# A change to a kernel

A Trainium2 kernel in raw Bass. Each change is traced through the code before it is run; then its result is given, and at the end why.

## The inputs

From the reference program:

~~~python
D_MODEL = 1024
BATCH = 1
SEQ = 512
DEPTH = 1
RWKV_HEADS = 8
RWKV_HEAD = 64
RWKV_WIDTH = RWKV_HEADS * RWKV_HEAD
DECAY_LORA = 64
AAA_LORA = 64
GATE_LORA = 128
RWKV_COLS = 3 * RWKV_WIDTH + DECAY_LORA + AAA_LORA + GATE_LORA
RWKV_SPLITS = [RWKV_WIDTH, 2 * RWKV_WIDTH, 3 * RWKV_WIDTH,
               3 * RWKV_WIDTH + DECAY_LORA, 3 * RWKV_WIDTH + DECAY_LORA + AAA_LORA]
DECAY_SCALE = 0.606531
LN_X_EPS = 64e-5
ATT_HEADS = 8
ATT_HEAD = 64
ATT_WIDTH = ATT_HEADS * ATT_HEAD
ATT_COLS = 3 * ATT_WIDTH
MOBA_BLOCK = 256
MOBA_TOPK = 3
Q_BLOCK = 128
ROPE_THETA = 10000.0
GATE_COLS = 2 * D_MODEL
IN_COLS = RWKV_COLS + ATT_COLS + GATE_COLS
N_GROUPS = 4
EXPERTS_PER_GROUP = 8
N_EXPERTS = N_GROUPS * EXPERTS_PER_GROUP
EXPERT_TOPK = 2
D_EXPERT = D_MODEL // 2
NORM_EPS = 1e-6
NEG_INF = -1e30
kernel_name = 'hybrid_rwkv7_moba_hmoe'
~~~

The reference program's inputs, by name, type and shape:

~~~text
x: float32 [1, 512, 1024]
c: float32 [1, 1024]
w_ada: float32 [1, 1024, 6144]
b_ada: float32 [1, 6144]
ln1_g: float32 [1, 1024]
ln2_g: float32 [1, 1024]
w_in: float32 [1, 1024, 5376]
mu_shift: float32 [1, 1792]
w0: float32 [1, 512]
w_lora_up: float32 [1, 64, 512]
a0: float32 [1, 512]
a_lora_up: float32 [1, 64, 512]
g_lora_up: float32 [1, 128, 512]
k_k: float32 [1, 512]
k_a: float32 [1, 512]
r_k: float32 [1, 8, 64]
lnx_g: float32 [1, 512]
lnx_b: float32 [1, 512]
q_norm_g: float32 [1, 64]
k_norm_g: float32 [1, 64]
w_br_rwkv: float32 [1, 512, 1024]
w_br_moba: float32 [1, 512, 1024]
w_out: float32 [1, 1024, 1024]
w_rg: float32 [1, 1024, 4]
b_rg: float32 [1, 4]
w_re: float32 [1, 1024, 32]
b_re: float32 [1, 32]
w1: float32 [1, 32, 1024, 512]
w3: float32 [1, 32, 1024, 512]
w2: float32 [1, 32, 512, 1024]
~~~

## The kernel

This version passes the check below. Parts that the changes do not touch are left out, as marked.

~~~python
import numpy as np
import concourse.bass as bass
from concourse import mybir
from contextlib import ExitStack
P = 128
SEQ, D = 512, 1024
TT = SEQ // P
KT = D // P
HD = 64
HEADS = 8
W = HEADS * HD
CT = W // P
RW_COLS, ATT_COLS = 3 * W + 256, 3 * W
CH = 64
NCH = SEQ // CH
DECAY = 0.606531
LN_X_EPS, NORM_EPS = 64e-5, 1e-6
NEXP, GROUPS, EPG = 32, 4, 8
# ... lines 19 to 42 left out
    half = HD // 2
# ... lines 44 to 57 left out
    at, cols = {}, 0
    for k, v in parts.items():
        at[k] = (cols, v.shape[1])
# ... lines 61 to 66 left out
def hybrid_layer(nc, A, out):
# ... lines 68 to 71 left out
    with ctx:
        def sem(name):
            return ctx.enter_context(nc.semaphore(name))
# ... lines 75 to 91 left out
        banks = [ctx.enter_context(nc.psum_tensor(f"banks{i}", [P, 2, 512], f32)) for i in range(4)]
        bank = [banks[i // 2][:, i % 2, :] for i in range(8)]
        def const(name, parts=P):
            at, n = CONST_AT[name]
            return consts[0:parts, at:at + n]
# ... lines 97 to 102 left out
        zr, ahat = zr_all[:, 0:14, :], zr_all[:, 14:14 + CT, :]
# ... lines 104 to 107 left out
        small = sb("small", [P, 64])
        eps_x, eps2 = small[:, 60:61], small[:, 58:59]
# ... lines 110 to 115 left out
        one = small[:, 59:60]
# ... lines 117 to 124 left out
        row_heads = small[:, 56:57]
# ... lines 126 to 129 left out
        decay_end = sb("decay_end", [P, CT, NCH])
        decay_end2 = sb("decay_end2", [P, TT, HEADS])
        flat = ring[:, :, :, :].rearrange("p s k n -> p (s k n)")
        def group_part(k, at, n, heads=4):
            return flat[:, 3072 * k + at:3072 * k + at + n].rearrange("p (h n) -> p h n", h=heads)
        NG = 4
        FORMS = [flat[:, 3072 * k:3072 * k + 1280].rearrange("p (f h n) -> p f h n", f=5, h=4) for k in range(NG)]
        RB, KR, TT_, AK, BT = range(5)
        INV, INVT, PP, XX = ([group_part(k, at, 256) for k in range(NG)] for at in (1280, 1536, 1792, 2048))
        WU, HH = ([group_part(k, at, n) for k in range(NG)] for at, n in ((2304, 512), (2816, 256)))
# ... lines 140 to 145 stand in the diff
        rms_qk = zr[:, 12, 192:256]
        stat = zr[:, 12, 256:320]
        qT, kT = (tokm[:, i, :, :, :].rearrange("p c a b -> p c (a b)") for i in range(2))
        PROB = [flat[:, at:at + 1024].rearrange("p (o n) -> p o n", o=2) for at in (4096, 5120, 0)]
        PROBT = [flat[:, 6144 + 1024 * b:7168 + 1024 * b].rearrange("p (o n) -> p o n", o=2) for b in range(2)]
        pair_masks = zr[:, 12, 320:448].bitcast(bf16)
        ident_bf, mask_bf = pair_masks[:, 0:P], pair_masks[:, P:2 * P]
        rsum = zr[:, 13, 0:2 * P].rearrange("p (b n) -> p b n", b=2)
        NUNIT = HEADS // 2 * TT
# ... lines 155 to 159 left out
        y_squares = ada_buf[:, 1:5, :]
# ... lines 161 to 218 left out
        NOT_LESS, PLACE = (rt2[:, 640 + 128 * i:768 + 128 * i].rearrange("p (t n) -> p t n", n=NEXP) for i in range(2))
# ... lines 220 to 237 left out
        s_gqk, ssq_qk, sqrt_qk, rstd_qk, rope_done = sem("s_gqk"), sem("ssq_qk"), sem("sqrt_qk"), sem("rstd_qk"), sem("rope_done")
# ... lines 239 to 268 left out
        solve_mm, solve_v, solve_a = ([sem(f"{n}{k}") for k in range(NG)] for n in ("solve_mm", "solve_v", "solve_a"))
# ... lines 270 to 277 left out
        chain_mm, chain_v, s_de2, out_y, out_a = sem("chain_mm"), sem("chain_v"), sem("s_de2"), sem("out_y"), sem("out_a")
# ... lines 279 to 359 left out
        def _(sp):
# ... lines 361 to 385 left out
            for i, (src, _, _) in enumerate(items):
# ... lines 387 to 391 left out
                if i == N_BEFORE_MERGE + 2:
                    sp.wait_ge(gn_done, CT)
# ... lines 394 to 478 left out
        MM_EVENTS = ["ab", "t0", "x", "r0", "p1", "n1", "r1", "p2", "n2", "r2", "p3", "n3", "r3", "p4", "n4", "r4", "p5", "m5", "wu", "gh"]
        V_EVENTS = ["me", "mo", "tt", "n0", "p1", "p2", "p3", "p4", "p5", "g", "q"]
        A_EVENTS = ["bt", "x", "r0", "n1", "r1", "n2", "r2", "n3", "r3", "n4", "r4", "m5", "wu", "h"]
        W13_BASE = tuple(2 * len(events) for events in (MM_EVENTS, V_EVENTS, A_EVENTS))
        mm_at = lambda half, e: len(MM_EVENTS) * half + MM_EVENTS.index(e) + 1
# ... lines 484 to 493 left out
        def _(act):
# ... lines 495 to 498 left out
            for t in range(TT):
                act.wait_ge(s_sum[t], 16)
                act.activation(squares[:, t, :], x[:, t, :], ACT.Square,
                               accum_out=small[:, 16 + t:17 + t]).then_inc(first_act, 1)
            act.wait_ge(first_dve, 1)
            act.activation(small[:, 28:32], small[:, 20:24], ACT.Sqrt).then_inc(first_act, 1)
            act.wait_ge(s_vecs, 32)
            act.activation(small[:, 8:8 + KT], c_col, ACT.Silu).then_inc(first_act, 1)
            act.wait_ge(first_turned, 2)
            act.activation(rstd_rows, bank[7][:, :], ACT.Copy).then_inc(first_act, 1)
            def cut_hi(dst, src):
                act.activation(dst, src, ACT.Copy).then_inc(cut_a, 1)
# ... lines 511 to 536 left out
            def scaled(j):
                act.wait_ge(z_mm, j + 1)
                act.activation(zr[:, Z_TILES[j], :], z_bank(j)[:, :], ACT.Copy, scale=mu1[:, Z_TILES[j]:Z_TILES[j] + 1]).then_inc(z_scaled, 1)
            def turn_copy(ct, t):
                act.wait_ge(turn_mm, TT * ct + t + 1)
                act.activation(tokm[:, t, ct, :, :].rearrange("p a b -> p (a b)"), bank[7][:, :], ACT.Copy).then_inc(turn_a, 1)
            def att_copy(g):
                h, t = g // 2, 2 * (g % 2)
                act.wait_ge(att_mm, g + 1)
                act.activation(qkv[:, t:t + 2, 256 * h:256 * h + 256], bank[4 + g % 3][:, :].rearrange("p (t n) -> p t n", t=2), ACT.Copy).then_inc(att_out, 1)
# ... lines 547 to 554 left out
            def squared(ct):
                act.wait_ge(z_shifted, 3 + 3 * ct)
                act.activation(xp[2], zr[:, 4 + ct, :], ACT.Square, scale=col["k_k"][:, ct:ct + 1]).then_inc(prep_a, 1)
            def key_factors(ct):
# ... lines 559 to 562 left out
                act.activation(ahat[:, ct, :], zr[:, 4 + ct, :], ACT.Copy, scale=col["k_k"][:, ct:ct + 1]).then_inc(prep_a, 1)
            def key_norm(ct):
                act.wait_ge(prep_mm, 2 * ct + 1)
                act.activation(xp[2], bank[2][:, :], ACT.Sqrt).then_inc(prep_a, 1)
# ... lines 567 to 639 left out
            def end_keys(half, k):
                sc, g = 2 * half + k // 2, k % 2
                act.activation(FORMS[k][:, BT, :, :].rearrange("p (j o) n -> p j o n", o=2),
                               tokm[:, sc, 2 * g:2 * g + 2, 1, :].rearrange("p j (o n) -> p j o n", o=2), ACT.Copy).then_inc(solve_a[k], 1)
            def solve_copy(half, ev, *groups):
                for k in groups:
                    a_, b_ = bank[2 * k], bank[2 * k + 1]
                    by_head = banks[k][:, :, 128:256].rearrange("p o (a n) -> p o a n", a=2)
                    act.wait_ge(solve_mm[k], mm_at(half, "gh" if ev == "h" else ev))
                    if ev == "wu":
                        src, dst = b_[:, :], WU[k].rearrange("p h n -> p (h n)")
                    elif ev in ("x", "h"):
                        src, dst = b_[:, 0:256], (XX if ev == "x" else HH)[k].rearrange("p h n -> p (h n)")
                    elif ev[0] == "r":
                        src, dst = a_[:, 256:512], INVT[k].rearrange("p h n -> p (h n)")
# ... lines 655 to 689 stand in the diff
                act.activation((qT, kT)[j // 4][:, j % 4, :], bank[QK_BANK[i]][:, :], ACT.Copy, scale=(1.0 if j // 4 else -HD ** -0.5)).then_inc(qk_a, 1)
            def gate_out(ct):
                act.wait_ge(gn_mm, GN_MM[f"gate{ct}"])
                if ct == 3:
                    act.wait_ge(gn_done, 1)
                act.activation(gates[ct], bank[GATE_BANK[ct]][:, :], ACT.Copy).then_inc(gn_a, 1)
            for i in range(3):
                turned_qk(i)
            act.wait_ge(gn_mm, GN_MM["squares"])
            act.activation(gn_rows, bank[3][:, :], ACT.Sqrt, bias=eps_x, scale=1.0 / HD).then_inc(gn_a, 1)
            turned_qk(3)
            act.activation(small[:, 57:58], one, ACT.Exp)
            def exps(u):
# ... lines 703 to 706 left out
                for odd in range(2):
                    act.activation(PROB[u % 3][:, odd, 0:P * (i + 1)], banks[u % 2][:, odd, 0:P * (i + 1)], ACT.Exp, bias=stat[:, at + odd:at + odd + 1],
                                   scale=-1.0, accum_out=stat[:, at + 4 + odd:at + 5 + odd]).then_inc(exp_a, 1)
            def turned_probs(u):
# ... lines 711 to 714 left out
                act.activation(PROBT[u % 2][:, :, 0:n], banks[2][:, :, 0:n], ACT.Copy).then_inc(pt_a, 1)
            def cut_item(n):
# ... lines 717 to 720 left out
                elif free:
# ... lines 722 to 724 left out
            def cut_branch(dst, src):
                act.activation(dst, src, ACT.Copy).then_inc(br_a, 1)
# ... lines 727 to 745 left out
            def ada_copy(n):
                act.wait_ge(ada_mm, n + 5)
                act.activation(mod[:, n - 4, :], bank[4 + n % 4][:, :], ACT.Copy).then_inc(ada_out, 1)
# ... lines 749 to 781 left out
            def turned_h2(t, n):
# ... lines 783 to 785 left out
                act.activation(h2T_high[t] if n else h2T_low[:, :, P * t:P * t + P], h2t_bank(t, n)[:, :].rearrange("p (k n) -> p k n", k=4), ACT.Copy).then_inc(h2t_a, 1)
# ... lines 787 to 789 left out
            def norm_root(t):
                half_square(1, t)
                act.wait_ge(var2, t + 1)
                act.activation(ln_stat[:, 12 + t:13 + t], ln_stat[:, 8 + t:9 + t], ACT.Sqrt, scale=1.0 / D, bias=eps2).then_inc(ssq2, 1)
# ... lines 794 to 816 left out
            def turn_pair(p):
                act.wait_ge(xt_mm, p + 1)
                for half in range(2):
                    act.activation(xT[:, 4 * half:4 * half + 4, :], turned(half), ACT.Copy).then_inc(xt_a, 1)
            turn_pair(0)
            for e in range(NEXP):
# ... lines 823 to 827 left out
                act.activation(hidT[:, :, :].rearrange("p k n -> p (k n)"), bank[4][:, 0:4 * SLOTS], ACT.Copy).then_inc(ht_a, 1)
                if e and e % 2 == 0:
                    if e > 2:
                        act.wait_ge(prod_mm, TT * (e // 2 - 1))
                    for n in range(2):
                        act.wait_ge(y_v, 2 * (e - 1) + n + 1)
                        act.activation(rows_hi[:, 512 * n:512 * n + 512], pair_rows[:, 512 * n:512 * n + 512], ACT.Copy).then_inc(rows_cut_a, 1)
            n_over = act.value_load(passes[0:1, 0:1], min_val=0, max_val=MAXOV)
            with act.If(n_over > 0):
                with act.Fori(0, n_over) as j:
                    act.wait_ge(ov_xt, j + 1)
                    act.activation(xT[:, :, 0:SLOTS], turned_over, ACT.Copy).then_inc(ov_xe, 1)
# ... lines 840 to 842 left out
                    act.activation(hidT[:, :, :].rearrange("p k n -> p (k n)"), bank[4][:, 0:4 * SLOTS], ACT.Copy).then_inc(ov_hte, 1)
        @block.gpsimd
        def _(pool):
            made = [0]
            def seq(ins):
                made[0] += 1
                ins.then_inc(pool_chain, 1)
                pool.wait_ge(pool_chain, made[0])
            turn_buf = ada_buf[:, 0, :]
            pool.wait_ge(prep_done, CT)
            pool.wait_ge(lora_mm, 2 * CT)
# ... lines 854 to 866 left out
            pool.tensor_scalar(ssq, ssq, 1.0 / HD, NORM_EPS, ALU.mult, ALU.add).then_inc(ssq_qk, 1)
            pool.wait_ge(rstd_qk, 1)
            pool.wait_ge(s_gqk, 32)
            for i in range(2 * TT):
# ... lines 871 to 880 left out
                pool.tensor_tensor(q, q, t1, ALU.add).then_inc(rope_done, 1)
# ... lines 882 to 884 left out
            pool.wait_ge(out_a, NCH)
# ... lines 886 to 899 left out
            pool.tensor_tensor(gtmp, L[:, :, 0:GROUPS], stats[0].unsqueeze(2).to_broadcast([P, TT, GROUPS]), ALU.subtract).then_inc(fresh_v, 1)
# ... lines 901 to 923 left out
        def _(dve):
            made = [0]
            def seq(ins):
                made[0] += 1
                ins.then_inc(dve_chain, 1)
# ... lines 929 to 936 left out
            for g in range(4):
                ins = dve.memset(row_heads[32 * g:32 * g + 1, :], 1.0)
# ... lines 939 to 943 left out
            dve.tensor_scalar(small[:, 20:24], small[:, 16:20], 1.0 / D, NORM_EPS, ALU.mult, ALU.add).then_inc(first_dve, 1)
            dve.wait_ge(first_act, ROOTS_AT)
            dve.reciprocal(small[:, 24:28], small[:, 28:32]).then_inc(first_dve, 1)
# ... lines 947 to 950 left out
            def mod1_half(b):
# ... lines 952 to 954 left out
                dve.scalar_tensor_tensor(scale1[:, c], scale1[:, c], 1.0, ln1[:, c], ALU.add, ALU.mult).then_inc(first_dve, 1)
# ... lines 956 to 972 left out
            def modulated_half(half):
                dve.wait_ge(first_dve, 2 + half + 1)
                for k in range(4 * half, 4 * half + 4):
                    if k % 2 == 0:
                        dve.tensor_scalar(hT[:, k + 1, :], hT[:, k + 1, :], scale1[:, k + 1:k + 2], shift1[:, k + 1:k + 2],
                                          ALU.mult, ALU.add).then_inc(turned_dve, 1)
# ... lines 979 to 990 left out
            dve.tensor_scalar(col["k_a1"], col["k_a"], -1.0, 1.0, ALU.mult, ALU.add).then_inc(first_dve, 1)
            dve.tensor_scalar(mu1, mu, -1.0, 1.0, ALU.mult, ALU.add).then_inc(first_dve, 1)
            chunks = lambda ap: ap.rearrange("p (c s) -> p c s", s=CH)
            def shifted(j):
                ct = Z_TILES[j]
                dve.wait_ge(z_scaled, j + 1)
                dve.scalar_tensor_tensor(zr[:, ct, 1:SEQ], z_bank(j)[:, 0:SEQ - 1], mu[:, ct:ct + 1], zr[:, ct, 1:SEQ],
                                         ALU.mult, ALU.add).then_inc(z_shifted, 1)
            def decay_sums(ct):
                dve.wait_ge(prep_a, 9 * ct + 1)
                dve.tensor_tensor_scan(xp[3], const("scan_keep"), xp[0], 0.0, ALU.mult, ALU.add).then_inc(scan_done, 1)
# ... lines 1002 to 1018 left out
            def hats(ct):
                r_, k_, a_ = zr[:, ct, :], zr[:, 4 + ct, :], ahat[:, ct, :]
# ... lines 1021 to 1023 left out
                dve.tensor_tensor(a_, a_, xp[0], ALU.mult).then_inc(eprev_in, 1)
# ... lines 1025 to 1061 left out
            key_direction(3)
            cut_first("att", 1, 0)
            cut_first("att", 1, 1)
            hats(3)
            value_bonus(2)
            ended_forms(3)
            for n in (2, 3):
                cut_first("att", n, 0)
                cut_first("att", n, 1)
            value_bonus(3)
# ... lines 1072 to 1077 stand in the diff
            def f4(ap):
                return ap.rearrange("p (h n) -> p h n", h=4)
            causal = const("causal2").rearrange("p (i n) -> p i n", i=2).unsqueeze(2).to_broadcast([P, 2, 4, CH])
            def masked_forms(half, k):
                dve.wait_ge(solve_mm[k], mm_at(half, "ab"))
                for odd in range(2):
                    dst = FORMS[k][:, 0:4, odd::2, :].rearrange("p (i f) h n -> p i (f h) n", i=2)
# ... lines 1085 to 1111 stand in the diff
                for c in range(2):
                    rows, toks = slice(HD * c, HD * c + HD), slice(P * sc + CH * c, P * sc + CH * c + CH)
                    for odd in range(2):
# ... lines 1115 to 1160 stand in the diff
                dve.reciprocal(gn_inverse[:, c], gn_rows[:, c]).then_inc(gn_v, 1)
            def normed(ct):
                dve.wait_ge(gn_mm, GN_MM[f"spread{ct}"])
                dve.scalar_tensor_tensor(ahat[:, ct, :], ahat[:, ct, :], col["lnx_g"][:, ct:ct + 1], bank[7][:, :], ALU.mult, ALU.mult).then_inc(gn_v, 1)
            def row_max(u):
                at = 8 * (u % 4)
                dve.wait_ge(s_mm, u + 1)
                dve.tensor_reduce(stat[:, at:at + 2], banks[u % 2][:, :, 0:P * (tile_of(u) + 1)], AX.X, ALU.min).then_inc(max_v, 1)
            def normalised(u):
                at, n = 8 * (u % 4), P * (tile_of(u) + 1)
                dve.wait_ge(exp_a, 2 * u + 2)
                seq(dve.reciprocal(stat[:, at + 6:at + 8], stat[:, at + 4:at + 6]))
# ... lines 1173 to 1186 left out
            def cut_branch_weights(b, q):
                c = quarter(q)
                cut_branch(br_lo(b)[:, :, c], slot_view(br_item(b), CT)[:, :, c], br_hi[:, :, c], 8 * b + q + 1)
# ... lines 1190 to 1207 left out
            def ada_piece(q):
# ... lines 1209 to 1214 left out
                dve.scalar_tensor_tensor(mod[:, n, :], ada_buf[:, q % NADA, :], small[:, 8 + k:9 + k], mod[:, n, :], ALU.mult, ALU.add).then_inc(ada_used, 1)
            for j in range(2 * KT):
# ... lines 1217 to 1222 left out
                else:
                    seq(dve.tensor_tensor(msc[j % 2], msc[j % 2], bank[j % 2][:, :], ALU.mult))
                    dve.tensor_tensor(merged[:, ct, :], merged[:, ct, :], msc[j % 2], ALU.add).then_inc(mg_v, 1)
# ... lines 1226 to 1245 left out
            def residual(j):
# ... lines 1247 to 1254 left out
                dve.tensor_tensor(xx, xx, out_sc[:, j % 4, :], ALU.add).then_inc(x2_done, 1)
            def norm2(t):
                dve.wait_ge(ssq2, TT + 2 * t + 1)
                dve.tensor_tensor(ln_stat[:, 8 + t:9 + t], ln_stat[:, t:t + 1], ln_stat[:, 4 + t:5 + t], ALU.add).then_inc(var2, 1)
                dve.wait_ge(ssq2, TT + 2 * t + 2)
                seq(dve.reciprocal(ln_stat[:, 12 + t:13 + t], ln_stat[:, 12 + t:13 + t]))
                for n in range(2):
                    c = slice(512 * n, 512 * n + 512)
                    dve.scalar_tensor_tensor(h2[:, t, c], h2[:, t, c], ln_stat[:, 12 + t:13 + t], shift2[:, c], ALU.mult, ALU.add).then_inc(h2_v, 1)
# ... lines 1264 to 1291 left out
            dve.tensor_scalar(gsel, gsel, -NEG, NEG, ALU.mult, ALU.add).then_inc(picks_v, 1)
# ... lines 1293 to 1295 left out
            def top_two(dst, of):
                for t in range(TT):
                    ins = dve.max(dst[:, t, :], of[:, t, :])
# ... lines 1299 to 1306 left out
            dve.tensor_tensor(PICKS, PLACE, places[:, :, 1:2].to_broadcast([P, TT, NEXP]), ALU.is_ge).then_inc(picks_v, 1)
# ... lines 1308 to 1311 left out
            dve.tensor_tensor(stats[5].unsqueeze(2), tops[:, :, 1:2], tops[:, :, 0:1], ALU.subtract).then_inc(exp_in, 1)
            for k in range(2):
                ins = dve.tensor_tensor(picks[:, k, :, :], PLACE, places[:, :, k:k + 1].to_broadcast([P, TT, NEXP]), ALU.is_equal)
# ... lines 1315 to 1335 left out
            def rows_of(table, at, n, done):
                seq(dve.tensor_scalar(empty[:, 0:n], table[:, 0:n], 0.0, float(BIG_INDEX), ALU.is_equal, ALU.mult))
                dve.scalar_tensor_tensor(slot_rows[:, at:at + n], table[:, 0:n], -1.0, empty[:, 0:n], ALU.add, ALU.add).then_inc(gather_v, 1)
# ... lines 1339 to 1342 left out
            dve.scalar_tensor_tensor(pair_slots[:, :], bank[4][:, 0:NP], -1.0, pair_empty, ALU.add, ALU.add).then_inc(gather_v, 1)
# ... lines 1344 to 1375 left out
            for j in range(MAXOV):
                ins = dve.tensor_scalar(ended[:, j, :], over_to[0:1, :], float(j), None, ALU.is_le)
# ... lines 1378 to 1386 left out
            def add_products(e):
                for q in (2 * e - 6, 2 * e - 5):
                    xx = x[:, q % TT, :].rearrange("p (a n) -> p a n", a=2)
                    dve.wait_ge(prod_mm, q + 1)
                    dve.tensor_tensor(xx, xx, product_banks(q)[:, :, :], ALU.add).then_inc(prod_v, 1)
# ... lines 1392 to 1432 left out
            with dve.If(n_over > 0):
                dve.sem_inc(ov_ready, 1)
                with dve.Fori(0, n_over) as j:
# ... lines 1436 to 1443 left out
                    for i in range(2 * TT):
                        xx = x[:, i // 2, 512 * (i % 2):512 * (i % 2) + 512]
                        ins = dve.tensor_tensor(xx, xx, bank[i][:, :], ALU.add)
                    ins.then_inc(ov_ready, 1)
            for n in range(2):
                for t in range(TT):
                    xx = x[:, t, 512 * n:512 * n + 512]
                    dve.wait_ge(last_mm, TT * n + t + 1)
                    dve.tensor_tensor(xx, xx, bank[TT * n + t][:, :], ALU.add).then_inc(s_final, 1)
        @block.tensor
        def _(pe):
# ... lines 1455 to 1516 left out
            def key_squares(ct):
# ... lines 1518 to 1520 left out
                pe.matmul(bank[2][:, :], const("head_ones"), xp[2], start=True, stop=True).then_inc(prep_mm, 1)
            def bonus(ct):
# ... lines 1523 to 1527 left out
                pe.matmul(bank[3][:, :], const("head_ones"), xp[5], start=True, stop=True).then_inc(prep_mm, 1)
# ... lines 1529 to 1607 left out
            pe.wait_ge(prep_done, CT)
            pe.wait_ge(turn_a, TT * CT)
# ... lines 1610 to 1612 left out
            def forms(half, k):
                if half:
                    pe.wait_ge(chain_v, k + 1)
                    pe.wait_ge(out_a, k + 1)
                sc = 2 * half + k // 2
                for j in range(2):
                    ct = 2 * (k % 2) + j
                    for f in range(2):
                        for odd, c in ((0, 0), (1, 1), (0, 1), (1, 0)):
                            rows, toks = slice(HD * odd, HD * odd + HD), slice(P * sc + CH * c, P * sc + CH * c + CH)
                            key = (bhat[rows, ct, toks], zr[rows, 4 + ct, toks])[f]
                            onto = bank[2 * k + odd][CH * c:CH * c + CH, :].rearrange("p (q f n) -> p q f n", q=2, f=2)[:, :, f, CH * j:CH * j + CH]
                            mm = pe.matmul(onto, key, zr_all[rows, ct:ct + 15:14, toks], start=True, stop=True)
                mm.then_inc(solve_mm[k], 1)
            def solve_step(half, ev, *groups):
                for k in groups:
                    if ev in ("t0", "x"):
                        pe.wait_ge(solve_v[k], v_at(half, "tt"))
                    elif ev == "r0":
                        pe.wait_ge(solve_v[k], v_at(half, "n0"))
                    elif ev[0] == "r":
                        pe.wait_ge(solve_a[k], a_at(half, "n" + ev[1]))
                    elif ev[0] == "p":
                        pe.wait_ge(solve_a[k], a_at(half, f"r{int(ev[1]) - 1}"))
                    elif ev[0] in "nm":
                        pe.wait_ge(solve_v[k], v_at(half, "p" + ev[1]))
                    else:
                        pe.wait_ge(solve_a[k], a_at(half, {"wu": "m5", "gh": "wu"}[ev]))
                    group_step(half, k, ev)
            def group_step(half, k, ev):
                a_, b_ = bank[2 * k], bank[2 * k + 1]
                sc = 2 * half + k // 2
                if ev[0] == "r":
                    for a in range(2):
                        mm = pe.transpose(a_[:, 256 + P * a:256 + P * a + P], INV[k][:, 2 * a:2 * a + 2, :].rearrange("p h n -> p (h n)"), ident)
                    mm.then_inc(solve_mm[k], 1)
                    return
                for i in range(4):
# ... lines 1651 to 1653 left out
                    for c, rows, other in halves_of:
# ... lines 1655 to 1658 left out
                        elif ev == "x":
                            mm = pe.matmul(b_[rows, at], FORMS[k][rows, AK, i, :], V_, start=True, stop=True)
                        elif ev[0] == "p":
                            mm = pe.matmul(bank[2 * k + c][hc, half_at:half_at + CH], FORMS[k][rows, TT_, i, :], INV[k][rows, i, :], start=True, stop=True)
                        elif ev[0] == "n":
                            mm = pe.matmul(bank[2 * k + odd][rows, P + half_at:P + half_at + CH], turned, prod, start=True, stop=True)
                        elif ev == "m5":
                            mm = pe.matmul(bank[2 * k + odd][rows, P + half_at:P + half_at + CH], prod, turned, start=True, stop=True)
                        elif ev == "wu":
                            pe.matmul(b_[rows, P * i:P * i + HD], INVT[k][rows, i, :], Ah, start=True, stop=True)
                        else:
                            pe.matmul(a_[rows, :].rearrange("p (q h n) -> p q h n", q=2, h=4)[:, :, i, :], WU[k][rows, i, 0:HD], FORMS[k][rows, RB:BT + 1:BT, i, :], start=True, stop=True)
                    if ev == "wu":
                        for c, rows, other in halves_of:
                            mm = pe.matmul(b_[rows, P * i + HD:P * i + P], INVT[k][rows, i, :], XX[k][rows, i, :], start=True, stop=True)
                    elif ev == "gh":
                        for c, rows, other in halves_of:
                            pe.matmul(b_[other, at], tokm[rows, sc, ct, 1, hc], WU[k][rows, i, HD:P], start=True, stop=False)
                        for c, rows, other in halves_of:
                            mm = pe.matmul(b_[other, at], tokm[rows, sc, ct, 2, hc], tokm[rows, sc, ct, 0, hc], start=False, stop=True)
                mm.then_inc(solve_mm[k], 1)
            def chain(half, n):
                at, c = 4 * half + n, n % 2
                rows, to = slice(HD * c, HD * c + HD), slice(HD * (1 - c), HD * (1 - c) + HD)
                pe.wait_ge(solve_v[n], v_at(half, "q"))
                pe.wait_ge(chain_v, at)
                for k in (2 * (n // 2), 2 * (n // 2) + 1):
                    pe.wait_ge(solve_v[k], v_at(half, "g"))
                    for i in range(4):
                        h = 4 * (k % 2) + i
                        mm = pe.matmul(bank[2 * n][to, HD * h:HD * h + HD], GG[k][rows, i, :], STATE[rows, h, :], start=True, stop=True)
                mm.then_inc(chain_mm, 1)
            def outputs(half, n):
                at, rows = 4 * half + n, slice(CH * (n % 2), CH * (n % 2) + CH)
                sc = 2 * half + n // 2
                pe.wait_ge(solve_a[n], a_at(half, "h"))
                pe.wait_ge(chain_v, at)
                for k in (2 * (n // 2), 2 * (n // 2) + 1):
                    if at:
                        pe.wait_ge(solve_v[k], v_at(half, "q"))
                    for j in range(2):
                        ct = 2 * (k % 2) + j
                        dst = [bank[2 * n + 1][HD * odd:HD * odd + HD, CH * ct:CH * ct + CH] for odd in range(2)]
                        for odd in range(2):
                            i = 2 * j + odd
                            pe.matmul(dst[odd], WU[k][rows, i, HD:P], FORMS[k][rows, RB, i, :], start=True, stop=False)
                        for odd in range(2):
                            i = 2 * j + odd
                            mm = pe.matmul(dst[odd], tokm[rows, sc, ct, 0, HD * odd:HD * odd + HD], FORMS[k][rows, KR, i, :], start=False, stop=(at == 0))
                        if at:
                            for odd in range(2):
                                i = 2 * j + odd
                                mm = pe.matmul(dst[odd], STATE[rows, 2 * ct + odd, :], QQ[k][rows, i, :], start=False, stop=True)
                mm.then_inc(out_y, 1)
            def between(dst, n):
                for _ in range(n):
                    pe.matmul(dst, ident, ident, start=True, stop=True)
            for k in range(NG):
# ... lines 1717 to 1765 stand in the diff
                for t in range(TT):
                    if i < 2:
                        pe.wait_ge(rope_done, 2 * t + 1 + j // 4)
                    mm = pe.transpose(bank[QK_BANK[i]][:, P * t:P * t + P], qkv[:, t, c0:c0 + P], ident)
                mm.then_inc(qk_mm, 1)
            def output_gate(ct):
                pe.matmul(bank[GATE_BANK[ct]][:, :], lora_g[:, P * ct:P * ct + P], zr[:, 13, :], start=True, stop=True).then_inc(gn_mm, 1)
            def spread_inverse(ct):
                rows = slice(HD * (ct // 2), HD * (ct // 2) + HD)
                for h in range(2):
                    c = 32 * ct + 16 * h
                    mm = pe.matmul(bank[7][HD * h:HD * h + HD, :], ident[rows, c:c + 1].to_broadcast([HD, HD]), gn_inverse[rows, :], start=True, stop=True)
# ... lines 1778 to 1780 left out
            pe.wait_ge(out_a, NCH - 1)
            turn_qk(2)
            pe.wait_ge(out_a, NCH)
            for ct in range(CT):
                mm = pe.matmul(bank[3][32 * ct:32 * ct + 32, :], const("head_ones")[:, 48:80], y_squares[:, ct, :], start=True, stop=True)
            mm.then_inc(gn_mm, 1)
            turn_qk(3)
            def scores(u):
# ... lines 1789 to 1793 left out
                rows = [slice(HD * odd, HD * odd + HD) for odd in range(2)]
                for odd in range(2):
                    pe.matmul(banks[u % 2][:, odd, own], ident_bf, mask_bf, start=True, stop=False)
# ... lines 1797 to 1866 left out
            def project(j):
# ... lines 1868 to 1871 left out
                if j == 0:
                    pe.wait_ge(gn_done, CT)
# ... lines 1874 to 1885 left out
            def ada_rows(n):
# ... lines 1887 to 1889 left out
                pe.matmul(bank[4 + n % 4][:, :], one.to_broadcast([P, P]), mod[:, n - 4, :], start=True, stop=True).then_inc(ada_mm, 1)
# ... lines 1891 to 2134 left out
~~~

## The check

Each version is built for the chip and then run in the instruction-level simulator with its race detector on. The run must end, and the outputs must be finite and agree with the reference within bounds. A version can fail by a data race, a semaphore race, a deadlock, NaN or inf, wrong values, a read of memory that it has not written, or a refusal by the build. The simulator fills memory that was never written with NaN and refuses most reads of bytes that still belong to an earlier tile.

## Change 1, to the kernel above

~~~diff
--- before.py
+++ after.py
@@ -140,6 +140,7 @@
         GG, QQ = PP, INV
         HH_OF = [flat[:, 6144 * i:6144 * i + 6144].rearrange("p (g n) -> p g n", g=2)[:, :, 2816:3072] for i in range(2)]
         STATE = xs[0].rearrange("p (h n) -> p h n", h=HEADS)
+        pair_a, pair_b = (0, 1), (2, 3)
         DECAYS = mod[:, 1:5, :].rearrange("p a n -> p (a n)").rearrange("p (s h n) -> p s h n", s=TT, h=HEADS)
         gqk = zr[:, 12, 0:2 * HD].rearrange("p (a d) -> p a d", a=2)
         ssq = zr[:, 12, 128:192]
@@ -655,35 +656,58 @@
                     else:
                         src, dst = by_head, (INVT if ev == "m5" else INV)[k].rearrange("p (a o) n -> p o a n", o=2)
                     act.activation(dst, src, ACT.Copy).then_inc(solve_a[k], 1)
+            def state_start():
+                for k in pair_a:
+                    ins = act.activation(STATE[HD:P, 4 * k:4 * k + 4, :].rearrange("p h n -> p (h n)"), bank[2 * k + 1][HD:P, 0:256], ACT.Copy)
+                ins.then_inc(chain_v, 1)
+            def out_copy(half, n):
+                at = 4 * half + n
+                act.wait_ge(out_y, at + 1)
+                act.activation(y_squares[:, :, CH * at:CH * at + CH], bank[2 * n + 1][:, 0:256].rearrange("p (c t) -> p c t", c=CT), ACT.Square)
+                act.activation(ahat[:, :, CH * at:CH * at + CH], bank[2 * n + 1][:, 0:256].rearrange("p (c t) -> p c t", c=CT), ACT.Copy).then_inc(out_a, 1)
             act.wait_ge(turn_a, TT * CT)
+            for k in range(NG):
+                end_keys(0, k)
+            act.activation(small[:, 57:58], one, ACT.Sqrt)
             for half in range(2):
-                for k in range(NG):
-                    end_keys(half, k)
-                solve_copy(half, "x", 0, 1)
-                solve_copy(half, "r0", 0, 1)
-                solve_copy(half, "x", 2, 3)
-                solve_copy(half, "r0", 2, 3)
-                for n in range(1, 5):
-                    solve_copy(half, f"n{n}", 0, 1)
-                    solve_copy(half, f"r{n}", 0, 1)
-                    solve_copy(half, f"n{n}", 2, 3)
-                    solve_copy(half, f"r{n}", 2, 3)
+                solve_copy(half, "x", *pair_a)
+                if half:
+                    out_copy(0, 2)
+                solve_copy(half, "r0", *pair_a)
+                if half:
+                    out_copy(0, 3)
+                    for k in pair_b:
+                        end_keys(1, k)
+                solve_copy(half, "n1", *pair_a)
+                solve_copy(half, "r1", *pair_a)
+                solve_copy(half, "x", *pair_b)
+                solve_copy(half, "r0", *pair_b)
+                for n in range(2, 5):
+                    solve_copy(half, f"n{n}", *pair_a)
+                    solve_copy(half, f"r{n}", *pair_a)
+                    solve_copy(half, f"n{n - 1}", *pair_b)
+                    solve_copy(half, f"r{n - 1}", *pair_b)
+                solve_copy(half, "m5", *pair_a)
+                solve_copy(half, "wu", *pair_a)
+                solve_copy(half, "n4", *pair_b)
+                solve_copy(half, "r4", *pair_b)
+                solve_copy(half, "h", *pair_a)
                 if half == 0:
+                    state_start()
                     act.wait_ge(ssq_qk, 1)
                     act.activation(rms_qk, ssq, ACT.Sqrt).then_inc(sqrt_qk, 1)
-                solve_copy(half, "m5", 0, 1)
-                solve_copy(half, "wu", 0, 1)
-                solve_copy(half, "m5", 2, 3)
-                solve_copy(half, "wu", 2, 3)
-                solve_copy(half, "h", *range(NG))
+                out_copy(half, 0)
+                solve_copy(half, "m5", *pair_b)
+                out_copy(half, 1)
+                solve_copy(half, "wu", *pair_b)
+                solve_copy(half, "h", *pair_b)
                 if half == 0:
+                    for k in pair_a:
+                        end_keys(1, k)
                     act.activation(ident_bf, ident, ACT.Copy)
                     act.activation(mask_bf, const("diag_mask"), ACT.Copy)
-                for n in range(4):
-                    at = 4 * half + n
-                    act.wait_ge(out_y, at + 1)
-                    act.activation(y_squares[:, :, CH * at:CH * at + CH], bank[2 * n + 1][:, 0:256].rearrange("p (c t) -> p c t", c=CT), ACT.Square)
-                    act.activation(ahat[:, :, CH * at:CH * at + CH], bank[2 * n + 1][:, 0:256].rearrange("p (c t) -> p c t", c=CT), ACT.Copy).then_inc(out_a, 1)
+            out_copy(1, 2)
+            out_copy(1, 3)
             def turned_qk(i):
                 j = QK_ORDER[i]
                 act.wait_ge(qk_mm, i + 1)
@@ -1072,6 +1096,12 @@
             for n in (4, 5):
                 cut_first("att", n, 0)
                 cut_first("att", n, 1)
+            for half in range(2):
+                for c in range(2):
+                    ins = dve.tensor_copy(decay_end2[HD * c:HD * c + HD, :, half::2],
+                                          decay_end[HD * half:HD * half + HD, :, c::2].rearrange("p t s -> p s t"))
+            ins.then_inc(s_de2, 1)
+            dve.wait_ge(s_de2, 1)
             dve.wait_ge(att_mm, 12)
             def bc4(name):
                 return const(name).unsqueeze(1).to_broadcast([P, 4, CH])
@@ -1085,27 +1115,16 @@
                     dve.tensor_tensor(dst, bank[2 * k + odd][:, :].rearrange("p (i f n) -> p i f n", i=2, f=4), causal, ALU.mult).then_inc(solve_v[k], 1)
                 dve.wait_ge(solve_v[k], v_at(half, "mo"))
                 dve.tensor_tensor(FORMS[k][:, TT_], FORMS[k][:, TT_], bc4("eye2"), ALU.add).then_inc(solve_v[k], 1)
-            def chunk_decays():
-                for half in range(2):
-                    for c in range(2):
-                        ins = dve.tensor_copy(decay_end2[HD * c:HD * c + HD, :, half::2],
-                                              decay_end[HD * half:HD * half + HD, :, c::2].rearrange("p t s -> p s t"))
-                ins.then_inc(s_de2, 1)
-                dve.wait_ge(s_de2, 1)
-                dve.tensor_tensor(DECAYS.rearrange("p s h n -> p (s h) n"), const("eye2").unsqueeze(1).to_broadcast([P, TT * HEADS, CH]),
-                                  decay_end2.rearrange("p s h -> p (s h)").unsqueeze(2).to_broadcast([P, TT * HEADS, CH]), ALU.mult).then_inc(s_de2, 1)
+            def chunk_decays(sc):
+                dve.tensor_tensor(DECAYS[:, sc], const("eye2").unsqueeze(1).to_broadcast([P, HEADS, CH]),
+                                  decay_end2[:, sc, :].unsqueeze(2).to_broadcast([P, HEADS, CH]), ALU.mult).then_inc(s_de2, 1)
             def next_state(half, n):
                 at, to = 4 * half + n, slice(HD * (1 - n % 2), HD * (1 - n % 2) + HD)
                 for k in (2 * (n // 2), 2 * (n // 2) + 1):
                     dve.wait_ge(solve_a[k], a_at(half, "h"))
                 new = STATE[to].rearrange("p (g h) n -> p g (h n)", g=2)
-                if at == 0:
-                    dve.tensor_copy(new, HH_OF[n // 2][to]).then_inc(chain_v, 1)
-                else:
-                    dve.wait_ge(chain_mm, at)
-                    dve.tensor_tensor(new, bank[2 * n][to, :].rearrange("p (g n) -> p g n", g=2), HH_OF[n // 2][to], ALU.add).then_inc(chain_v, 1)
-            for k in range(NG):
-                masked_forms(0, k)
+                dve.wait_ge(chain_mm, at)
+                dve.tensor_tensor(new, bank[2 * n][to, :].rearrange("p (g n) -> p g n", g=2), HH_OF[n // 2][to], ALU.add).then_inc(chain_v, 1)
             def queries_added(half, k):
                 a_, sc, g = bank[2 * k], 2 * half + k // 2, k % 2
                 dve.wait_ge(solve_mm[k], mm_at(half, "gh"))
@@ -1115,46 +1134,57 @@
                         ins = dve.tensor_tensor(QQ[k][rows, odd::2, :], f4(a_[rows, 0:256])[:, odd::2, :],
                                                 zr[HD * odd:HD * odd + HD, 2 * g:2 * g + 2, toks], ALU.add)
                 ins.then_inc(solve_v[k], 1)
+            def first_inverse(half, *groups):
+                for k in groups:
+                    dve.wait_ge(solve_mm[k], mm_at(half, "t0"))
+                    dve.tensor_tensor(INV[k], f4(bank[2 * k][:, 0:256]), bc4("level0"), ALU.mult).then_inc(solve_v[k], 1)
+            def level_masked(half, n, *groups):
+                for k in groups:
+                    dve.wait_ge(solve_mm[k], mm_at(half, f"p{n}"))
+                    dve.tensor_tensor(PP[k].rearrange("p (a c) n -> p a c n", c=2), banks[k][:, :, 0:128].rearrange("p c (a n) -> p a c n", a=2),
+                                      const(f"level{n}").unsqueeze(1).unsqueeze(1).to_broadcast([P, 2, 2, CH]), ALU.mult).then_inc(solve_v[k], 1)
+            def state_factors(half, *groups):
+                for k in groups:
+                    sc, g = 2 * half + k // 2, k % 2
+                    dve.wait_ge(solve_mm[k], mm_at(half, "gh"))
+                    dve.wait_ge(s_de2, 2 + sc)
+                    dve.tensor_tensor(GG[k], f4(bank[2 * k][:, 256:512]), DECAYS[:, sc, 4 * g:4 * g + 4, :], ALU.add).then_inc(solve_v[k], 1)
+            masked_forms(0, 0)
+            masked_forms(0, 1)
             for half in range(2):
-                for ev in V_EVENTS[3:-1]:
-                    for k in range(NG):
-                        a_ = bank[2 * k]
-                        sc, g = 2 * half + k // 2, k % 2
-                        dve.wait_ge(solve_mm[k], mm_at(half, {"n0": "t0", "g": "gh"}.get(ev, ev)))
-                        if ev == "n0":
-                            ins = dve.tensor_tensor(INV[k], f4(a_[:, 0:256]), bc4("level0"), ALU.mult)
-                        elif ev[0] == "p":
-                            ins = dve.tensor_tensor(PP[k].rearrange("p (a c) n -> p a c n", c=2), banks[k][:, :, 0:128].rearrange("p c (a n) -> p a c n", a=2),
-                                                    const("level" + ev[1]).unsqueeze(1).unsqueeze(1).to_broadcast([P, 2, 2, CH]), ALU.mult)
-                        elif ev == "g":
-                            dve.wait_ge(s_de2, 2)
-                            ins = dve.tensor_tensor(GG[k], f4(a_[:, 256:512]), DECAYS[:, sc, 4 * g:4 * g + 4, :], ALU.add)
-                        ins.then_inc(solve_v[k], 1)
-                    if half == 0 and ev == "p2":
-                        chunk_decays()
-                    if half == 0 and ev == "p5":
-                        dve.wait_ge(sqrt_qk, 1)
-                        dve.reciprocal(ssq, rms_qk).then_inc(rstd_qk, 1)
-                if half == 0:
-                    next_state(0, 0)
-                    queries_added(0, 1)
-                    queries_added(0, 0)
-                    next_state(0, 1)
-                    queries_added(0, 2)
+                first_inverse(half, *pair_a)
+                if half:
                     queries_added(0, 3)
                     next_state(0, 2)
+                    next_state(0, 3)
+                level_masked(half, 1, *pair_a)
+                for k in pair_b:
+                    masked_forms(half, k)
+                level_masked(half, 2, *pair_a)
+                first_inverse(half, *pair_b)
+                for n in range(1, 4):
+                    level_masked(half, n, *pair_b)
+                    level_masked(half, n + 2, *pair_a)
+                    if n < 3:
+                        chunk_decays(2 * half + n - 1)
+                level_masked(half, 4, *pair_b)
+                state_factors(half, *pair_a)
+                queries_added(half, 1 - half)
+                level_masked(half, 5, *pair_b)
+                queries_added(half, half)
+                if half == 0:
+                    dve.wait_ge(sqrt_qk, 1)
+                    dve.reciprocal(ssq, rms_qk).then_inc(rstd_qk, 1)
+                    next_state(0, 1)
                     masked_forms(1, 0)
-                    next_state(0, 3)
-                    for k in range(1, NG):
-                        masked_forms(1, k)
+                    masked_forms(1, 1)
                 else:
-                    queries_added(1, 0)
-                    queries_added(1, 1)
                     next_state(1, 0)
-                    queries_added(1, 2)
                     next_state(1, 1)
-                    queries_added(1, 3)
-                    next_state(1, 2)
+                state_factors(half, *pair_b)
+                queries_added(half, 2)
+            next_state(1, 2)
+            queries_added(1, 3)
             def norm_inverse(half):
                 c = slice(256 * half, 256 * half + 256)
                 dve.wait_ge(gn_a, 1)
@@ -1717,49 +1747,65 @@
                 forms(0, k)
                 if k < NG - 1:
                     between(bank[7][:, 0:P], 4)
-            first_pair, last_pair = (0, 1), (2, 3)
             for half in range(2):
-                for k in range(NG):
-                    if half == 0 and k < NG - 1:
+                for k in pair_a:
+                    if half == 0:
                         pe.wait_ge(solve_v[k], v_at(0, "tt"))
                         between(bank[2 * k][:, 256:256 + P], 6)
                     solve_step(half, "t0", k)
-                solve_step(half, "x", *first_pair)
-                solve_step(half, "r0", *first_pair)
-                solve_step(half, "x", *last_pair)
-                solve_step(half, "p1", *first_pair)
-                solve_step(half, "r0", *last_pair)
-                for n in range(1, 5):
-                    solve_step(half, f"n{n}", *first_pair)
-                    solve_step(half, f"p{n}", *last_pair)
-                    solve_step(half, f"r{n}", *first_pair)
-                    solve_step(half, f"n{n}", *last_pair)
-                    solve_step(half, f"p{n + 1}", *first_pair)
-                    solve_step(half, f"r{n}", *last_pair)
-                solve_step(half, "m5", *first_pair)
-                solve_step(half, "p5", *last_pair)
-                solve_step(half, "wu", *first_pair)
-                solve_step(half, "m5", *last_pair)
-                solve_step(half, "gh", *first_pair)
-                solve_step(half, "wu", *last_pair)
-                solve_step(half, "gh", *last_pair)
-                if half == 0:
-                    chain(0, 1)
-                    outputs(0, 0)
-                    outputs(0, 1)
+                if half:
                     chain(0, 2)
-                    forms(1, 0)
+                solve_step(half, "x", *pair_a)
+                if half:
                     outputs(0, 2)
+                solve_step(half, "r0", *pair_a)
+                if half:
                     chain(0, 3)
-                    forms(1, 1)
+                solve_step(half, "p1", *pair_a)
+                if half:
                     outputs(0, 3)
                     forms(1, 2)
                     forms(1, 3)
+                solve_step(half, "n1", *pair_a)
+                solve_step(half, "r1", *pair_a)
+                solve_step(half, "t0", *pair_b)
+                solve_step(half, "p2", *pair_a)
+                solve_step(half, "x", *pair_b)
+                solve_step(half, "r0", *pair_b)
+                for n in range(2, 5):
+                    solve_step(half, f"n{n}", *pair_a)
+                    solve_step(half, f"p{n - 1}", *pair_b)
+                    solve_step(half, f"r{n}", *pair_a)
+                    solve_step(half, f"n{n - 1}", *pair_b)
+                    solve_step(half, f"p{n + 1}", *pair_a)
+                    solve_step(half, f"r{n - 1}", *pair_b)
+                solve_step(half, "m5", *pair_a)
+                solve_step(half, "p4", *pair_b)
+                solve_step(half, "wu", *pair_a)
+                solve_step(half, "n4", *pair_b)
+                solve_step(half, "gh", *pair_a)
+                solve_step(half, "r4", *pair_b)
+                solve_step(half, "p5", *pair_b)
+                if half == 0:
+                    outputs(0, 0)
+                    solve_step(0, "m5", *pair_b)
+                    chain(0, 1)
+                    outputs(0, 1)
+                    forms(1, 0)
+                    solve_step(0, "wu", *pair_b)
+                    forms(1, 1)
+                    solve_step(0, "gh", *pair_b)
                 else:
-                    for n in range(4):
-                        if n < 3:
-                            chain(1, n)
-                        outputs(1, n)
+                    chain(1, 0)
+                    outputs(1, 0)
+                    solve_step(1, "m5", *pair_b)
+                    chain(1, 1)
+                    outputs(1, 1)
+                    solve_step(1, "wu", *pair_b)
+                    solve_step(1, "gh", *pair_b)
+            chain(1, 2)
+            outputs(1, 2)
+            outputs(1, 3)
             def turn_qk(i):
                 j = QK_ORDER[i]
                 c0 = W * (j // 4) + P * (j % 4)
~~~

### Trace

1. The hunks, in the diff's order.
- Names: `pair_a, pair_b = (0, 1), (2, 3)`.
- ScalarE: `state_start` is new. It reads `bank[1]` and `bank[3]`, rows 64:128, columns 0:256, writes `STATE`, and increments `chain_v`. `out_copy` is the old output loop body. The solve copies are reordered, so pair b trails pair a and outputs 2 and 3 of half 0 move into half 1. `end_keys` moves, and an early Sqrt goes to `small[:, 57:58]`.
- VectorE: the `decay_end2` copies are hoisted, with `s_de2` at 1.
- VectorE: `chunk_decays(sc)` is split into four. `next_state` loses its `at == 0` branch.
- VectorE: the event loop becomes helpers in a new order, touching `INV`, `PP`, `GG`, `QQ` and `solve_v`.
- TensorE: the solve is reordered, and `outputs(0, 0)` now comes before `chain(0, 1)`.

2. Do the per-group counts still follow the event lists? VectorE, k=0, half 0: me, mo, tt, n0, p1, p2, p3, p4, p5, g, q. For k=3, half 0: the same list, with q as `queries_added(0, 3)` at the head of half 1, before `masked_forms(1, 3)`. ScalarE, k=2: bt, x, r0, n1 to r4 in turn, m5, wu, h, then bt of half 1 after `out_copy(0, 3)`. For k=0, bt of half 1 follows h. All of these match `V_EVENTS` and `A_EVENTS`. TensorE, k=2: ab, t0, x, r0, p1, n1, r1, ..., p5, m5, wu, gh; it matches too.

3. Do the `s_de2` counts meet their waits? The hoisted copy makes 1. `chunk_decays(0)` and `chunk_decays(1)` make 2 and 3 in half 0, and sc 2 and 3 make 4 and 5 in half 1. `dve.wait_ge(s_de2, 2 + sc)` asks for 2 and 3, then 4 and 5. Each is issued earlier on the same engine, so none blocks.

4. Does `chain_v` come to the right totals? `state_start` gives 1. `next_state(0, 1)` waits `chain_mm` >= 1, met by `chain(0, 1)`, and gives 2; the numbers go on to `next_state(1, 2)`, which waits 6 (the sixth chain) and gives 7. `outputs(1, 3)` has at = 7. The ScalarE and VectorE increments cannot swap, because `chain(0, 1)` itself waits `chain_v` >= 1.

5. Is there a cycle around the half boundary? `forms(1, 0)` needs out_a 1, from `out_copy(0, 0)`, which ScalarE issues before the m5 copies of pair b. `forms(1, 1)` needs out_a 2 and chain_v 2; `out_copy(0, 1)` follows the m5 copies, whose matmuls come earlier on TensorE. In half 1, `forms(1, 3)` needs out_a 4, from `out_copy(0, 3)` after the r0 copies of pair a, whose transposes also come earlier. VectorE reaches `next_state(0, 3)` before p1 of pair a, and TensorE issues `chain(0, 3)` before p1. No cycle is seen.

6. Are forms overwritten too early? `masked_forms(1, k)` rewrites `FORMS[k]`, read by `outputs(0, 1)` for k = 0, 1. It waits the "ab" of half 1, issued after `outputs(0, 1)`. The Trainium skill (TensorE) states that matmuls start and complete in program order, so this closes. `end_keys(1, k)` rewrites BT after the h copy, which waited for gh; that closes too.

7. Now the removed branch. Before, the first state came from SBUF: `dve.tensor_copy(new, HH_OF[n // 2][to])`. Now ScalarE reads PSUM after the h copies of groups 0 and 1: `act.activation(STATE[HD:P, 4 * k:4 * k + 4, :]..., bank[2 * k + 1][HD:P, 0:256], ACT.Copy)`. The h copy of k=0 reads `b_[:, 0:256]` of bank 1 and increments `solve_a[0]` before this second read. Which write to bank 1 comes next?

8. On TensorE the order in half 0 is gh of pair a, r4 of pair b, p5 of pair b, then `outputs(0, 0)`. Its destination is `bank[2 * n + 1][HD * odd:HD * odd + HD, CH * ct:CH * ct + CH]`: with n = 0 that is bank 1, both row halves, and ct = 0 to 3 covers columns 0:256. These are the bytes that `state_start` reads for k = 0.

9. What holds `outputs(0, 0)` back? `pe.wait_ge(solve_a[n], a_at(half, "h"))` is `solve_a[0]` >= 14, met when the k = 0 h copy ends. `pe.wait_ge(chain_v, at)` has at = 0 and holds for any value. The q waits sit under `if at:` and are skipped.

10. Might an earlier TensorE wait imply that `state_start` is over? p5 of pair b waits `solve_a[2]` and `solve_a[3]` at r4, and those copies stand before `solve_copy(half, "h", *pair_a)` on ScalarE. No wait up to `outputs(0, 0)` is on anything issued after the h copies. In the other direction, `state_start` has no wait at all, so nothing makes it follow `outputs(0, 0)`.

11. By hand: ScalarE finishes h(0), and `solve_a[0]` becomes 14. ScalarE then has h(1) on bank 3 to run, and only afterwards the k = 0 read of bank 1. TensorE, with p5 issued, is free to start its writes into bank 1 at once. The first matmul has `start=True`, so it overwrites the initial state. In the old order `chain(0, 1)`, which waits `chain_v` >= 1, stood in front of `outputs(0, 0)`; now it stands behind. The Trainium skill's PSUM page adds that two engines on one bank and quadrant at once raise a collision and give wrong reads.

12. Does k = 1 have the same fault? Bank 3 is written by `outputs(0, 1)`, issued after `chain(0, 1)` with its `chain_v` >= 1. The increment sits on the last activation of `state_start`, so bank 3 is safe. In half 1 `outputs(1, 0)` again writes bank 1, but there is no `state_start`, so the h wait is enough.

13. Are the reused `INV`, `PP` buffers safe? `first_inverse(1, 0)` rewrites `QQ[0]` after "t0" of half 1, later on TensorE than `outputs(0, 1)`; `GG[2]` is rewritten after p1 of pair b, later than `chain(0, 3)`. Both close.

14. Weighing: event counts, totals and the wait graph hold, so no hang is expected. The one fault found is the unordered pair in bank 1: the ScalarE read in `state_start` against the TensorE write of `outputs(0, 0)`. No schedule orders it by a semaphore, so the race detector should report it in half 0, before any wrong output is compared. The forecast is a data race.

Verdict before the run: it fails with a data race (chance of passing: 4 in 100).

### Result

The version failed with a data race.

~~~text
PsumBankConflict: PSUM bank conflict (core 0): PE WRITE(banks0) and the earlier Activation READ(banks0) both use PSUM bank 1, partitions 64-95, and nothing orders them: the earlier instruction is Activation instruction #177 and engine PE is only synchronized with Activation instructions through #175.
Prior Instruction I-863 : ACT Activation out=[dt.float32@mod_set+262144:[[4096, 64], [1, 256]]] in=[dt.float32@banks0_set+66048:[[1024, 64], [1, 256]], 0, 1, 0] func=ActivationFunctionType.Copy 
Current Instruction I-5506 :  PE Matmult out=[dt.float32@banks0_set+66048:[[1024, 64], [1, 64]]] in=[dt.float32@ring_set+64:[[12288, 64], [1, 64]], dt.float32@ring_set+2496:[[12288, 64], [1, 64]]] start_tensor_calc=True stop_tensor_calc=False tile_size=(64, 64) tile_position=(0, 64) 
~~~

## Trying a fix

Step 11 found this. Activation #177, `I-863`, is the k = 0 read in `state_start`; `I-5506` is the first matmul of `outputs(0, 0)`. TensorE's synchronization through #175 fits the group 0 h copy. Both name bank 1, partitions 64-95. The repair must make that output wait for `state_start`.

~~~diff
--- before.py
+++ after.py
@@ -1723,5 +1723,5 @@
                 sc = 2 * half + n // 2
                 pe.wait_ge(solve_a[n], a_at(half, "h"))
-                pe.wait_ge(chain_v, at)
+                pe.wait_ge(chain_v, max(at, 1))
                 for k in (2 * (n // 2), 2 * (n // 2) + 1):
                     if at:
~~~

`outputs(0, 0)` now waits for the increment on the last activation of `state_start`, which follows the bank 1 read; all other outputs keep their counts. No cycle arises: `state_start` needs only gh of pair a and r4 of pair b, both issued earlier. The second `chain_v` increment needs `chain(0, 1)`, still later, so the wait is not ambiguous. The remaining risk is a hidden fault in the reordered halves or in left-out lines. Chance of passing: 88 in 100.

The patched version passed the check.

The run confirms that `max(at, 1)` ends the conflict and shows no second fault; it was not run on a chip. The patch cures the fault. It gives up one overlap: `outputs(0, 0)` now waits for the k = 1 read of bank 3 too. "`I-5506` is the first matmul of `outputs(0, 0)`" is wrong: the first has odd = 0 and writes rows 0:64, and `I-5506` is the second.

## Why change 1 failed

The rule is the message's own: two engines' accesses to one PSUM bank and the same 32-partition quadrant need an order between them. In the version before the change the `outputs` waits were enough, because the first state came from SBUF (`HH_OF`) and the h copy was the last ScalarE read of bank 1 before `outputs(0, 0)`.

The Trainium skill's PSUM page says that accesses which overlap in time collide and that colliding reads mostly get wrong data. By the code, a write that lands before the read also destroys state data. So a chip is exposed to harm (not run).

The trace in hindsight. The forecast was right. Steps 9 and 10 decided it: at = 0 empties the `chain_v` wait, and no other wait reaches past the h copies.

Step 11 is false in "The first matmul has `start=True`, so it overwrites the initial state": that matmul writes rows 0:64, while the state is read from rows 64:128. The odd = 1 matmul, also with `start=True`, is the first to meet it, in columns 0:64. Step 8's last sentence has the same slip: of the two row halves that `outputs(0, 0)` writes, `state_start` reads only rows 64:128.

The patched version bears out step 12's claim that bank 3 is safe and step 5's finding of no cycle, in the simulator only.

To carry over. When another engine's read of a PSUM bank is added after the copy that a later matmul's semaphore wait covers, check that the matmul, or an instruction before it on its engine, waits for an increment that comes only after the new read is over. Evaluate that wait at the first index too, where a threshold of 0 orders nothing.
